# A change to a kernel

A Trainium2 kernel in Tile. Each change is traced through the code before it is run; then its result is given, and at the end why.

## The inputs

From the reference program:

~~~python
D_MODEL = 1024
BATCH = 1
SEQ = 1024
DEPTH = 2
DEC_BATCH = 8
DEC_SEQ = 16
PAST_LEN = 512
CHUNK = 64
A_WIDTH = 256
A_GROUPS = 4
A_GDIM = A_WIDTH // A_GROUPS
A_CHUNK = 128
B_HEADS = 4
B_DK = 64
B_DV = 64
B_KWIDTH = B_HEADS * B_DK
B_WIDTH = B_HEADS * B_DV
C_HEADS = 8
C_KV_HEADS = 2
C_REP = C_HEADS // C_KV_HEADS
C_HEAD_DIM = 64
C_WIDTH = C_HEADS * C_HEAD_DIM
C_KV_WIDTH = C_KV_HEADS * C_HEAD_DIM
WINDOW = 128
WIN_CHUNKS = WINDOW // CHUNK
CACHE_ROWS = min(WINDOW, PAST_LEN)
ROPE_DIM = C_HEAD_DIM // 4
ROPE_THETA = 500000.0
MIX_WIDTH = A_WIDTH + B_WIDTH + C_WIDTH
IN_SIZES = (A_WIDTH, A_WIDTH, A_WIDTH, B_KWIDTH, B_KWIDTH, B_WIDTH, B_WIDTH, C_WIDTH, C_KV_WIDTH, C_KV_WIDTH, C_WIDTH)
IN_WIDTH = sum(IN_SIZES)
DEEPNORM_ALPHA = (2 * DEPTH) ** 0.25
DEEPNORM_BETA = (8 * DEPTH) ** -0.25
LN_EPS = 1e-5
RMS_EPS = 1e-6
kernel_name = "hybrid_stream_gmlp_hgrn2_swa_step"
_drawn_inputs = setup_inputs
def setup_inputs(seed: int = 0) -> dict:
    key = jax.random.key(seed)
    ks = jax.random.split(key, 16)
    nrm = jax.random.normal
    f32 = jnp.float32
    return {
        "x_prompt": nrm(ks[0], (BATCH, SEQ, D_MODEL), f32),
        "x_sample": nrm(ks[1], (DEC_BATCH, DEC_SEQ, D_MODEL), f32),
        "cache_k": nrm(ks[2], (DEPTH, DEC_BATCH, CACHE_ROWS, C_KV_HEADS, C_HEAD_DIM), f32),
        "cache_v": nrm(ks[3], (DEPTH, DEC_BATCH, CACHE_ROWS, C_KV_HEADS, C_HEAD_DIM), f32),
        "state_hgrn": 0.5 * nrm(ks[4], (DEPTH, DEC_BATCH, B_HEADS, B_DK, B_DV), f32),
        "w_in": nrm(ks[5], (DEPTH, D_MODEL, IN_WIDTH), f32) * D_MODEL ** -0.5,
        "ln_v_g": 1.0 + 0.02 * nrm(ks[6], (DEPTH, A_WIDTH), f32),
        "ln_v_b": 0.02 * nrm(ks[7], (DEPTH, A_WIDTH), f32),
        "w_s": nrm(ks[8], (DEPTH, A_GROUPS, A_CHUNK, A_CHUNK), f32) * A_CHUNK ** -0.5,
        "b_s": 1.0 + 0.02 * nrm(ks[9], (DEPTH, A_GROUPS, A_CHUNK), f32),
        "lb_param": 0.1 * nrm(ks[10], (DEPTH, B_KWIDTH), f32),
        "norm_b_g": 1.0 + 0.02 * nrm(ks[11], (DEPTH, B_DV), f32),
        "sinks": 0.5 * nrm(ks[12], (DEPTH, C_HEADS), f32),
        "w_out": nrm(ks[13], (DEPTH, MIX_WIDTH, D_MODEL), f32) * (MIX_WIDTH ** -0.5) * DEEPNORM_BETA,
        "ln_g": 1.0 + 0.02 * nrm(ks[14], (DEPTH, D_MODEL), f32),
        "ln_b": 0.02 * nrm(ks[15], (DEPTH, D_MODEL), f32),
    }
def setup_inputs(seed=0):
    import zlib
    import numpy as np
    out = dict(_drawn_inputs(seed))
    spreads = {}
    factors = {'cache_k': 2.711,
     'state_hgrn': 2.893,
     'ln_v_g': 7.674,
     'ln_v_b': 7.883,
     'b_s': 27.216,
     'norm_b_g': 23.945,
     'sinks': 64.0}
    for name, (base, spread) in spreads.items():
        noise = np.random.default_rng([zlib.crc32(name.encode()), seed]).standard_normal(out[name].shape)
        drawn = base * np.exp(spread * noise) if base else spread * noise
        out[name] = __import__('jax').numpy.asarray(drawn.astype(out[name].dtype))
    for name, factor in factors.items():
        out[name] = (out[name] * factor).astype(out[name].dtype)
    return out
~~~

## The kernel

This version passes the check below.

~~~python
import numpy as np
from contextlib import ExitStack
import concourse.bass as bass
import concourse.tile as tile
from concourse import mybir
from concourse._compat import with_exitstack
F32 = mybir.dt.float32
F32R = mybir.dt.float32r
BF16 = mybir.dt.bfloat16
U32 = mybir.dt.uint32
AF = mybir.ActivationFunctionType
ALU = mybir.AluOpType
AX = mybir.AxisListType
PSUM = bass.MemoryType.PSUM
DRAM = bass.MemoryType.DRAM
DEPTH = 2
D = 1024
P = 128
CB = 256
ALPHA = float((2 * DEPTH) ** 0.25)
LN_EPS = 1e-5
RMS_EPS = 1e-6
TINY = float(2.0 ** -60)
NWST = 2
WDVE = (3,)
NB1 = 3
NC4 = 3
GROUPS = ((0, 1, 2), (3, 4, "s"), (5, 6, 7))
SG = 1
LEVELS = (32, 16, 8, 4)
_O = {}
_off = 0
for _n, _w in (("idn", 128), ("bo", 128), ("mAp", 128), ("mAs", 128), ("m4", 128), ("cos", 144), ("sin", 144),
               ("bo2", 2), ("par", 2), ("mh", 8), ("rmp", 128), ("rms", 128)):
    _O[_n] = (_off, _w)
    _off += _w
NCONST = _off
def _constants():
    c = np.zeros((128, NCONST), np.float32)
    def put(n, a):
        o, w = _O[n]
        c[:, o:o + w] = a
    j = np.arange(128)[:, None]
    i = np.arange(128)[None, :]
    put("idn", np.eye(128))
    put("bo", (j // 64 == i // 64))
    put("mAp", (j // 64 == i // 64) & (i // 8 > j // 8))
    put("mAs", (j // 16 == i // 16) & (i // 8 > j // 8))
    put("m4", (j // 8 == i // 8) & (i // 4 > j // 4))
    inv = np.power(500000.0, -np.arange(0, 16, 2) / 16.0).astype(np.float32)
    pos = np.concatenate([512 + np.tile(np.arange(16), 8), np.arange(1024)]).astype(np.float32)
    ang = (pos[:, None] * inv[None, :]).astype(np.float32).astype(np.float64)
    cos, sin = np.cos(ang), np.sin(ang)
    lay = lambda a: a.reshape(9, 128, 16).transpose(1, 0, 2).reshape(128, 144)
    put("cos", lay(np.concatenate([cos, cos], 1)))
    put("sin", lay(np.concatenate([-sin, sin], 1)))
    put("bo2", (j // 64 == np.arange(2)[None]) / 256.0)
    put("par", (j // 16 % 2 == np.arange(2)[None]))
    put("mh", -0.5)
    t = np.arange(128)
    put("rmp", (t % 64 != 0)[None])
    put("rms", (t % 16 != 0)[None])
    return c
@with_exitstack
def body(ctx: ExitStack, tc: tile.TileContext, A, O, cst):
    nc = tc.nc
    act, dve, pool, pe = nc.scalar, nc.vector, nc.gpsimd, nc.tensor
    kp = ctx.enter_context(tc.tile_pool(name="kp", bufs=1))
    sp = ctx.enter_context(tc.tile_pool(name="sp", bufs=1))
    ps_mm = ctx.enter_context(tc.tile_pool(name="ps_mm", bufs=2, space=PSUM))
    ps_ax = ctx.enter_context(tc.tile_pool(name="ps_ax", bufs=6, space=PSUM))
    dp = ctx.enter_context(tc.tile_pool(name="dp", bufs=1, space=DRAM))
    uid = [0]
    def T(tag, shape, bufs, dt=F32):
        uid[0] += 1
        return sp.tile(shape, dt, tag=tag, bufs=bufs, name=f"{tag}_{uid[0]}")
    def K(name, shape, dt=F32):
        return kp.tile(shape, dt, tag=name, name=name)
    def MM(shape):
        uid[0] += 1
        return ps_mm.tile(shape, F32, tag="mm", name=f"mm_{uid[0]}")
    def AXT(shape):
        uid[0] += 1
        return ps_ax.tile(shape, F32, tag="ax", name=f"ax_{uid[0]}")
    def copy(o, i):
        return act.activation(o, i, AF.Copy)
    rings = {}
    def acquire(tag, bufs, *writers):
        r = rings.setdefault(tag, [0, []])
        r[0] += 1
        k = r[0] - 1 - bufs
        if k >= 0:
            for w in writers:
                tc.add_manual_dep(w.ins, r[1][k].ins.name, mybir.DependencyInfo(
                    mybir.DependencyClass.NoSync, mybir.DependencyReason.SCHED_ONLY), reason="ring order")
    def release(tag, ins, n=1):
        rings[tag][1] += [ins] * n
    def tt(e, o, a, b, op):
        return e.tensor_tensor(o, a, b, op=op)
    def split(hi, lo, src, lo_eng):
        w = copy(hi, src)
        tt(lo_eng, lo, src, hi.bitcast(F32), ALU.subtract)
        return w
    ct = K("ct", [P, NCONST])
    nc.sync.dma_start(ct[:, 0:P], cst[:, 0:P])
    def C(n):
        o, w = _O[n]
        return ct[:, o:o + w]
    idn, bo, m4 = C("idn"), C("bo"), C("m4").bitcast(U32)
    bo2, par, mh = C("bo2"), C("par"), C("mh")
    cosT = C("cos").rearrange("p (t c) -> p t c", c=16)
    sinT = C("sin").rearrange("p (t c) -> p t c", c=16)
    mrow = K("mrow", [1, 320], BF16)
    dve.memset(mrow[:, 0:64], 1.0)
    dve.memset(mrow[:, 64:128], 0.0)
    dve.memset(mrow[:, 128:192], 1.0)
    dve.memset(mrow[:, 192:320], -1e30)
    m_lo, m_hi, m_neg = mrow[:, 0:128], mrow[:, 64:192], mrow[:, 192:320]
    sinkP = K("sinkP", [P, DEPTH, 8])
    nsinkP = K("nsinkP", [P, DEPTH, 8])
    sinkG = K("sinkG", [64, DEPTH, 2])
    sinkS = K("sinkS", [64, DEPTH, 2, 2])
    nsinkS = K("nsinkS", [64, DEPTH, 2, 2])
    lbt = K("lbt", [P, 2, DEPTH])
    lbm, lbe = K("lbm", [P, 2]), K("lbe", [P, 2, DEPTH])
    lbd, lb, lbo = K("lbd", [P, 2]), K("lb", [P, 2]), K("lbo", [P, 2])
    def params():
        nc.sync.dma_start(ct[:, P:], cst[:, P:])
        nc.sync.dma_start(sinkP.rearrange("p l h -> p (l h)"),
                          A["sinks"].rearrange("l h -> (l h)").partition_broadcast(P))
        dve.tensor_scalar(nsinkP, sinkP, -1.0, None, ALU.mult)
        for r in range(4):
            for l in range(DEPTH):
                nc.sync.dma_start(sinkG[r * 16:(r + 1) * 16, l, :].unsqueeze(2),
                                  A["sinks"][l].rearrange("(g r) -> g r", r=4)[:, r:r + 1].partition_broadcast(16))
        for b in range(2):
            dve.tensor_copy(sinkS[:, :, b, :], sinkG)
        dve.tensor_scalar(nsinkS, sinkS, -1.0, None, ALU.mult)
        for l in range(DEPTH):
            nc.sync.dma_start(lbt[:, :, l], A["lb_param"][l].rearrange("(q p) -> p q", p=P))
        tt(dve, lbm, lbt[:, :, 0], lbt[:, :, 1], ALU.max)
        tt(dve, lbe, lbt, lbm.unsqueeze(2).to_broadcast([P, 2, DEPTH]), ALU.subtract)
        act.activation(lbe, lbe, AF.Exp)
        tt(dve, lbd, lbe[:, :, 0], lbe[:, :, 1], ALU.add)
        dve.reciprocal(lbd, lbd)
        tt(dve, lb, lbe[:, :, 1], lbd, ALU.mult)
        dve.tensor_scalar(lbo, lb, -1.0, 1.0, ALU.mult, ALU.add)
    x1 = dp.tile([9 * P, D], F32, tag="x1", name="x1")
    def xrows(l, t):
        if l > 0:
            i = 0 if t == "s" else t + 1
            return x1[i * P:(i + 1) * P, :]
        return A["x_sample"].rearrange("b t d -> (b t) d") if t == "s" else A["x_prompt"][0, t * P:(t + 1) * P, :]
    def yrows(l, t):
        if l + 1 < DEPTH:
            i = 0 if t == "s" else t + 1
            return x1[i * P:(i + 1) * P, :]
        return O["y_sample"].rearrange("b t d -> (b t) d") if t == "s" else O["y_prompt"][0, t * P:(t + 1) * P, :]
    lay = {l: {} for l in range(DEPTH)}
    def setup_out(l):
        d = lay[l]
        for n, k in (("ln_g", "lng"), ("ln_b", "lnb")):
            d[k] = T(k, [P, D], 1)
            nc.sync.dma_start(d[k], A[n][l].partition_broadcast(P))
    def setup_b(l):
        d = lay[l]
        ng = T("ng", [P, 1], 2)
        for h in range(2):
            nc.sync.dma_start(ng[h * 64:(h + 1) * 64, :], A["norm_b_g"][l].unsqueeze(1))
        dve.tensor_scalar(ng, ng, 0.25, None, ALU.mult)
        S = T("S", [P, 2, 64], 2)
        acquire("S", 1, dve.memset(S, 0.0))
        d["ng"], d["S"] = ng, S
    def setup_a(l):
        d = lay[l]
        for n, k in (("ln_v_g", "vg"), ("ln_v_b", "vb")):
            d[k] = T(k, [P, 256], 1)
            nc.sync.dma_start(d[k], A[n][l].partition_broadcast(P))
        bsP, bsS = T("bsP", [P, 4], 2), T("bsS", [P, 4], 2)
        nc.sync.dma_start(bsP, A["b_s"][l].rearrange("g i -> i g"))
        for b in range(8):
            nc.sync.dma_start(bsS[b * 16:(b + 1) * 16, :], A["b_s"][l][:, 0:16].rearrange("g i -> i g"))
        d["bsP"], d["bsS"] = bsP, bsS
        d["raw"] = []
        raw = T("kvt", [P, 4, P], 1)
        acquire("kvt", 1, nc.sync.dma_start(raw, A["w_s"][l].rearrange("g i j -> i g j")))
        yield
        wsP, wsS = T("wsP", [P, 4, P], 1), T("wsS", [P, 4, P], 1)
        d["wsP"], d["wsS"] = wsP, wsS
        ps = AXT([P, 4, P])
        for g in range(4):
            tr = pe.transpose(ps[:, g, :], raw[:, g, :], idn)
        release("kvt", tr)
        copy(wsP, ps)
        dve.memset(wsP[64:128, :, 0:64], 0.0)
        raw = T("kvt", [P, 4, P], 1)
        acquire("kvt", 1, pool.memset(raw, 0.0))
        for b in range(8):
            s = slice(b * 16, (b + 1) * 16)
            nc.sync.dma_start(raw[s, :, s], A["w_s"][l][:, 0:16, 0:16].rearrange("g i j -> i g j"))
        yield
        ps = AXT([P, 4, P])
        for g in range(4):
            tr = pe.transpose(ps[:, g, :], raw[:, g, :], idn)
        release("kvt", tr)
        copy(wsS, ps)
    order = [(l, g) for l in range(DEPTH) for g in range(3)]
    IN_COLS = (2304, 1792, 2048, 1024, 768, 1280, 1536, 256, 2560, 2816, 0, 512)
    wlist = []
    for n, (l, g) in enumerate(order):
        for b, c in enumerate(IN_COLS):
            wlist.append((A["w_in"][l], c))
            if b == 2 and n > 0:
                wlist += [(A["w_out"][order[n - 1][0]], cb * CB) for cb in range(4)]
    wlist += [(A["w_out"][order[-1][0]], cb * CB) for cb in range(4)]
    wq = []
    wpos = [0]
    def issue_w():
        if wpos[0] >= len(wlist):
            return
        src, c0 = wlist[wpos[0]]
        wpos[0] += 1
        with tc.high_priority(offset=4000):
            wh, wl = T("wh", [P, 8, CB], 2, F32R), T("wl", [P, 8, CB], 2, F32R)
            for kk in range(4):
                st = T("wst", [P, 2, CB], NWST)
                nc.sync.dma_start(st, src[kk * 256:(kk + 1) * 256, c0:c0 + CB].rearrange("(k p) n -> p k n", p=P))
                split(wh[:, 2 * kk:2 * kk + 2, :], wl[:, 2 * kk:2 * kk + 2, :], st, dve if kk in WDVE else pool)
        wq.append((wh, wl))
    def next_w():
        w = wq.pop(0)
        issue_w()
        return w
    lanes = {"C": [], "B": [], "X": []}
    def step(name):
        lane = lanes[name]
        if lane:
            try:
                next(lane[0])
            except StopIteration:
                lane.pop(0)
                step(name) if name != "X" else None
    def drain(*names):
        while any(lanes[n] for n in names):
            for n in names:
                step(n)
    def tick():
        for n in ("C", "B", "X"):
            for _ in range(rate.get(n, 1)):
                step(n)
    rate = {}
    def prod(out, lh, ll, rh, rl):
        n = 0
        for a, b in ((lh, rh), (ll, rh), (lh, rl)):
            for k in range(8):
                pe.matmul(out, a(k), b(k), start=n == 0, stop=n == 23)
                n += 1
    def tok_major(w, x, tt_, evac):
        ps = MM([P, CB])
        prod(ps, lambda k: x[0][:, k, tt_ * P:(tt_ + 1) * P], lambda k: x[1][:, k, tt_ * P:(tt_ + 1) * P],
             lambda k: w[0][:, k, :], lambda k: w[1][:, k, :])
        evac(ps)
        tick()
    def feat_major(w, x, u, evac):
        ps = MM([P, 384])
        prod(ps, lambda k: w[0][:, k, u * P:(u + 1) * P], lambda k: w[1][:, k, u * P:(u + 1) * P],
             lambda k: x[0][:, k, :], lambda k: x[1][:, k, :])
        evac(ps)
        tick()
    def silu2(ps, n, out=None):
        t = T("tanh", [P, 384], 1)[:, 0:n]
        act.activation(t, ps, AF.Tanh, scale=0.5)
        out = t if out is None else out
        dve.scalar_tensor_tensor(out, t, 1.0, ps, ALU.add, ALU.mult)
        return out
    def rstd(out, var, eps):
        dve.tensor_scalar(out, var, eps, None, ALU.add)
        pool.tensor_tensor(out, out, mh[:, :out.shape[-1]], op=ALU.pow)
    kT = K("kT", [P, 4, 2, P], F32R)
    xh, xl = K("xh", [P, 8, 384], F32R), K("xl", [P, 8, 384], F32R)
    mixh, mixl = K("mixh", [P, 8, 384], F32R), K("mixl", [P, 8, 384], F32R)
    x, mix = (xh, xl), (mixh, mixl)
    def load_x(l, tiles):
        r = []
        for t in tiles:
            xr = T("xrow", [P, D], 3)
            nc.sync.dma_start(xr, xrows(l, t))
            r.append(xr)
        return r
    def build_x(xr, tl):
        for hf in range(2):
            ps = AXT([P, 4, P])
            for k in range(4):
                pe.transpose(ps[:, k, :], xr[:, (4 * hf + k) * P:(4 * hf + k + 1) * P], idn)
            o = (slice(None), slice(4 * hf, 4 * hf + 4), slice(tl * P, (tl + 1) * P))
            split(xh[o], xl[o], ps, dve)
    def rope(l, t, qk):
        ti = 0 if t == "s" else t + 1
        a, b = T("otmp", [P, 10, 16], 1), T("rot", [P, 10, 16], 1)
        cb = cosT[:, ti:ti + 1, :].to_broadcast([P, 10, 16])
        s0 = sinT[:, ti:ti + 1, 0:8].to_broadcast([P, 10, 8])
        s1 = sinT[:, ti:ti + 1, 8:16].to_broadcast([P, 10, 8])
        tt(dve, a, qk[:, :, 0:16], cb, ALU.mult)
        tt(dve, b[:, :, 0:8], qk[:, :, 8:16], s0, ALU.mult)
        tt(dve, b[:, :, 8:16], qk[:, :, 0:8], s1, ALU.mult)
        tt(dve, qk[:, :, 0:16], a, b, ALU.add)
        if t == "s":
            nc.sync.dma_start(O["new_k_sample"][l].rearrange("b t g d -> (b t) g d"), qk[:, 8:10, :])
        elif t == 7:
            nc.sync.dma_start(O["new_k_prompt"][l, 0], qk[:, 8:10, :])
    def qk_split(qk):
        qhl = T("c4", [P, 8, 2, 64], NC4, F32R)
        acquire("c4", NC4, split(qhl[:, :, 0, :], qhl[:, :, 1, :], qk[:, 0:8, :], dve))
        kd = T("kd", [P, 2, 2, 2, 64], 1, F32R)
        acquire("kd", 1, split(kd[:, :, 0], kd[:, :, 1], qk[:, 8:10, :].unsqueeze(2).to_broadcast([P, 2, 2, 64]), dve))
        return qhl, kd
    def k_transpose(kd):
        ps = AXT([P, 4, P])
        for c in range(4):
            tr = pe.transpose(ps[:, c, :], kd[:, c // 2, c % 2].rearrange("p a d -> p (a d)").bitcast(F32), idn)
        release("kd", tr)
        return ps
    def transposes(qhl, kd, slot, smp):
        copy(kT[:, :, slot, :], k_transpose(kd))
        qT = T("qT", [P, 8, P], 1, F32R)
        for hf in range(2):
            ps = AXT([P, 4, P])
            for h in range(4):
                tr = pe.transpose(ps[:, h, :], qhl[:, 4 * hf + h].rearrange("p a d -> p (a d)").bitcast(F32), idn)
            if smp:
                copy(qT.rearrange("p h t -> p (h t)").rearrange("p (b h i) -> p h b i", h=8, i=16)[:, 4 * hf:4 * hf + 4],
                     ps.rearrange("p h (b i) -> p h b i", i=16))
            else:
                copy(qT[:, 4 * hf:4 * hf + 4, :], ps)
        release("c4", tr)
        return qT
    def scores(l, t, g, qT):
        first, so = t == 0, t % 2
        sl = slice(so * P, (so + 1) * P) if first else slice(0, 256)
        m = T("sm", [P, 20], 12)
        mx, nM, rs, es, rc = (m[:, 4 * i:4 * i + 4] for i in range(5))
        pss = []
        for j in range(2):
            ps = AXT([P, 2, 256])
            pss.append(ps)
            for hh in range(2):
                for c in range(2):
                    kk = kT[:, 2 * g + c, so, :] if first else kT[:, 2 * g + c, :, :].rearrange("p s k -> p (s k)")
                    pe.matmul(ps[:, hh, sl], qT[:, 4 * g + 2 * j + hh, :], kk, start=hh + c == 0, stop=False)
            pe.matmul(ps[:, :, so * P + 64:so * P + 128], m_lo, m_neg, start=False, stop=first)
            if not first:
                pe.matmul(ps[:, :, (1 - so) * P:(1 - so) * P + 64], m_hi, m_neg, start=False, stop=True)
            dve.tensor_reduce(mx[:, 2 * j:2 * j + 2], ps[:, :, sl], AX.X, ALU.max)
        gs = slice(4 * g, 4 * g + 4)
        dve.scalar_tensor_tensor(nM, mx, -0.125, nsinkP[:, l, gs], ALU.mult, ALU.min)
        tt(dve, es, sinkP[:, l, gs], nM, ALU.add)
        pt = T("c4", [P, 4, 256], NC4)
        acquire("c4", NC4, *[act.activation(pt[:, h, sl], pss[h // 2][:, h % 2, sl], AF.Exp, bias=nM[:, h:h + 1],
                                            scale=0.125, accum_out=rs[:, h:h + 1]) for h in range(4)])
        act.activation(es, es, AF.Exp)
        tt(dve, es, es, rs, ALU.add)
        dve.reciprocal(rc, es)
        for h in range(4):
            dve.tensor_scalar(pt[:, h, sl], pt[:, h, sl], rc[:, h:h + 1], None, ALU.mult)
        return pt
    def p_transpose(pt, b, last):
        ps = AXT([P, 4, P])
        for h in range(4):
            tr = pe.transpose(ps[:, h, :], pt[:, h, b * P:(b + 1) * P], idn)
        ph, pl = T("php", [P, 4, P], 4, F32R), T("php", [P, 4, P], 4, F32R)
        acquire("php", 4, split(ph, pl, ps, dve))
        acquire("php", 4)
        if last:
            release("c4", tr)
        return ph, pl
    def attend(g, pso, vv, pp, first, last, oT):
        for n in range(2):
            mm = pe.matmul(pso.rearrange("p h t -> p (h t)"), vv[:, g].rearrange("p a d -> p (a d)"),
                           pp[n].rearrange("p h t -> p (h t)"), start=first and n == 0, stop=last and n == 1)
        release("php", mm, 2)
        if not last:
            return
        po = pso.rearrange("p (r two) t -> p r two t", two=2)
        tmp = T("otmp", [P, 2, P], 1)
        copy(tmp[0:64], po[64:128, :, 0, :])
        copy(tmp[64:128], po[0:64, :, 1, :])
        tt(dve, oT[0:64, 2 * g:2 * g + 2, :], po[0:64, :, 0, :], tmp[0:64], ALU.add)
        tt(dve, oT[64:128, 2 * g:2 * g + 2, :], po[64:128, :, 1, :], tmp[64:128], ALU.add)
    def lane_c(l, tiles, qks, vhl, vprev, vraw, oT):
        todo = [(tl, t) for tl, t in enumerate(tiles) if t != "s"]
        nt = len(todo)
        smp = nt < 3
        blocks = []
        for n, (tl, t) in enumerate(todo):
            for g in range(2):
                bs = [(1 - t % 2, vhl[tl - 1] if tl else vprev)] if t else []
                blocks.append((n, tl, t, g, bs + [(t % 2, vhl[tl])]))
        pre = qk_split(qks[todo[0][0]])
        yield
        qT = transposes(*pre, todo[0][1] % 2, False)
        yield
        pts, pps, pso = {}, {}, {}
        sgen = None
        for k in range(2 * len(blocks) + 4):
            u, ph = divmod(k, 2)
            if u >= 2 and u - 2 < len(blocks):
                n, tl, t, g, bs = blocks[u - 2]
                if ph == 0:
                    pso[u - 2] = AXT([P, 4, P])
                if ph < len(bs):
                    attend(g, pso[u - 2], bs[ph][1], pps.pop((u - 2, ph)), ph == 0, ph == len(bs) - 1,
                           oT[:, :, tl * P:(tl + 1) * P])
            if u >= 1 and u - 1 < len(blocks):
                bs = blocks[u - 1][4]
                if ph < len(bs):
                    pps[(u - 1, ph)] = p_transpose(pts[u - 1], bs[ph][0], ph == len(bs) - 1)
            if ph == 0 and u < len(blocks):
                n, tl, t, g, bs = blocks[u]
                pts[u] = scores(l, t, g, qT)
                if g == 0:
                    pre = qk_split(qks[todo[n + 1][0]]) if n + 1 < nt else (qk_split(qks[2]) if smp else None)
            if ph == 1 and u < len(blocks) and blocks[u][3] == 1:
                n = blocks[u][0]
                if n + 1 < nt:
                    qT = transposes(*pre, todo[n + 1][1] % 2, False)
                elif smp:
                    sgen = attn_sample(l, pre, oT[:, :, 2 * P:3 * P], vraw)
                    next(sgen)
            elif sgen is not None:
                next(sgen)
            yield
        if sgen is not None:
            yield from sgen
    def attn_sample(l, pre, oT, vown):
        qT = transposes(*pre, 1, True).rearrange("p h t -> p (h t)")
        ld = {}
        def load_k(bp):
            ckr = T("ckr", [P, 2, 2, 64], 1)
            nc.sync.dma_start(ckr.rearrange("p b g d -> p b (g d)"),
                              A["cache_k"][l, 2 * bp:2 * bp + 2].rearrange("b r g d -> r b (g d)"))
            return ckr
        def load_v(bp):
            cvr = T("cvr", [P, 4, 64], 1)
            nc.sync.dma_start(cvr.rearrange("p (b g) d -> p b (g d)", b=2),
                              A["cache_v"][l, 2 * bp:2 * bp + 2].rearrange("b r g d -> r b (g d)"))
            vnr = T("vnr", [16, 4, 64], 1)
            for b in range(2):
                r0 = (2 * bp + b) * 16
                nc.sync.dma_start(vnr[:, 2 * b:2 * b + 2, :].rearrange("p g d -> p (g d)"), vown[r0:r0 + 16, :])
            return cvr, vnr
        def k_split(ckr, b):
            kdc = T("kd", [P, 2, 2, 2, 64], 1, F32R)
            acquire("kd", 1, split(kdc[:, :, 0], kdc[:, :, 1], ckr[:, b].unsqueeze(2).to_broadcast([P, 2, 2, 64]), dve))
            return kdc
        ckr = load_k(0)
        yield
        psn = AXT([64, 8, 2, 16])
        for b in range(8):
            for g in range(2):
                for c in range(2):
                    pe.matmul(psn[:, b, g, :], qT[:, b * 128 + g * 64:b * 128 + g * 64 + 64],
                              kT[:, 2 * g + c, 1, b * 16:(b + 1) * 16], start=c == 0, stop=c == 1)
        sn = T("sn", [64, 16, 16], 1)
        copy(sn, psn.rearrange("p b g k -> p (b g) k"))
        mxn = T("mxn", [64, 16], 1)
        dve.tensor_reduce(mxn, sn, AX.X, ALU.max)
        kd = k_split(ckr, 0)
        yield
        kTc, pts, pcs, vs = {}, {}, {}, {}
        NB = 4
        for k in range(2 * NB + 6):
            u, ph = divmod(k, 2)
            if ph == 0 and 0 <= u - 3 < NB:
                bp = u - 3
                vc, vn, pc, pw = pcs.pop(bp)
                pso = AXT([P, 4, 64])
                for n in range(4):
                    vv = vc[:, n].rearrange("p a d -> p (a d)")
                    vw = vn[:, n].rearrange("p a d -> p (a d)")
                    for q, (a, b) in enumerate(((vv, pc[:, 0, n]), (vv, pc[:, 1, n]), (vw, pw[:, 0, n]),
                                                (vw, pw[:, 1, n]))):
                        mm = pe.matmul(pso[:, n, :], a, b, start=q == 0, stop=q == 3)
                release("php", mm, 4)
                po = pso.rearrange("p (b g) (r two t) -> p b (g r) two t", b=2, two=2, t=16)
                tmp = T("otmp", [P, 2, 4, 16], 1)
                for b in range(2):
                    bs = slice((2 * bp + b) * 16, (2 * bp + b + 1) * 16)
                    copy(tmp[0:64, b], po[64:128, b, :, 0, :])
                    copy(tmp[64:128, b], po[0:64, b, :, 1, :])
                    tt(dve, oT[0:64, :, bs], po[0:64, b, :, 0, :], tmp[0:64, b], ALU.add)
                    tt(dve, oT[64:128, :, bs], po[64:128, b, :, 1, :], tmp[64:128, b], ALU.add)
            if ph == 0 and 0 <= u - 2 < NB:
                bp = u - 2
                pt = pts.pop(bp)
                psc = AXT([P, 4, 64])
                for n in range(4):
                    pe.transpose(psc[:, n, :], pt[:, n, 0:128], idn[0:64, 0:64])
                psw = AXT([16, 4, 64])
                for n in range(4):
                    tr = pe.transpose(psw[:, n, :], pt[:, n, 128:144], idn[0:64, 0:64])
                release("c4", tr)
                cvr, vnr = vs.pop(bp)
                vc = T("php", [P, 4, 2, 64], 4, F32R)
                acquire("php", 4, split(vc[:, :, 0, :], vc[:, :, 1, :], cvr, dve))
                vn = T("php", [16, 4, 2, 64], 4, F32R)
                acquire("php", 4, split(vn[:, :, 0, :], vn[:, :, 1, :], vnr, dve))
                pc = T("php", [P, 2, 4, 64], 4, F32R)
                acquire("php", 4, split(pc[:, 0], pc[:, 1], psc, dve))
                pw = T("php", [16, 2, 4, 64], 4, F32R)
                acquire("php", 4, split(pw[:, 0], pw[:, 1], psw, dve))
                pcs[bp] = (vc, vn, pc, pw)
            if ph == 0 and 0 <= u - 1 < NB:
                bp = u - 1
                ps = AXT([64, 4, P])
                for b in range(2):
                    for g in range(2):
                        q0 = (2 * bp + b) * 128 + g * 64
                        for c in range(2):
                            mm = pe.matmul(ps[:, 2 * b + g, :], qT[:, q0:q0 + 64], kTc[bp][:, b, 2 * g + c, :],
                                           start=c == 0, stop=c == 1)
                release("c4", mm)
                m = T("sm", [64, 24], 12)
                mx, nM, rs, es, dn, rc = (m[:, 4 * i:4 * i + 4] for i in range(6))
                sk = sinkS[:, l].rearrange("p b g -> p (b g)")
                dve.tensor_reduce(mx, ps, AX.X, ALU.max)
                tt(dve, mx, mx, mxn[:, 4 * bp:4 * bp + 4], ALU.max)
                dve.scalar_tensor_tensor(nM, mx, -0.125, nsinkS[:, l].rearrange("p b g -> p (b g)"), ALU.mult, ALU.min)
                tt(dve, es, sk, nM, ALU.add)
                act.activation(es, es, AF.Exp)
                pt = T("c4", [64, 4, 144], NC4)
                nb = nM.unsqueeze(2)
                w0 = dve.scalar_tensor_tensor(pt[:, :, 0:128], ps, 0.125, nb.to_broadcast([64, 4, 128]), ALU.mult,
                                              ALU.add)
                w1 = dve.scalar_tensor_tensor(pt[:, :, 128:144], sn[:, 4 * bp:4 * bp + 4, :], 0.125,
                                              nb.to_broadcast([64, 4, 16]), ALU.mult, ALU.add)
                acquire("c4", NC4, w0, w1)
                act.activation(pt, pt, AF.Exp)
                dve.tensor_reduce(rs, pt, AX.X, ALU.add)
                tt(dve, dn, rs, es, ALU.add)
                dve.reciprocal(rc, dn)
                tt(dve, pt, pt, rc.unsqueeze(2).to_broadcast([64, 4, 144]), ALU.mult)
                pts[bp] = pt
                vs[bp] = load_v(bp)
            if u < NB:
                if ph == 0:
                    kTc[u] = T("c4", [P, 2, 4, P], NC4, F32R)
                wr = copy(kTc[u][:, ph], k_transpose(kd))
                if ph == 0:
                    acquire("c4", NC4, wr)
                    kd = k_split(ckr, 1)
                    if u + 1 < NB:
                        ckr = load_k(u + 1)
                elif u + 1 < NB:
                    kd = k_split(ckr, 0)
            yield
    def blk(a, s):
        return a.rearrange("p c (n s) -> p c n s", s=s)
    def dv(a, dl, base=0):
        o = {1: 256, 2: 448, 3: 576}[dl] - base
        return a[:, o:o + 64 * (4 - dl)].rearrange("p (c n s) -> p c n s", c=2, s=4 - dl)
    def hpre(t, tl, q2, kk, G):
        sl = slice(tl * P, (tl + 1) * P)
        smp = t == "s"
        levels = LEVELS[2:] if smp else LEVELS
        nl = len(levels)
        CH = 16 if smp else 64
        Gt, qt, kt = G[:, :, sl], q2[:, :, sl], kk[:, :, sl]
        X, F = T("X", [P, 4, 2, P], 1), T("F", [P, 640], 1)
        QG, D0 = (T(k, [P, 2, P], 1) for k in ("EG", "D0"))
        KD = F[:, 0:256].rearrange("p (c t) -> p c t", c=2)
        gl = blk(Gt, CH)[:, :, :, CH - 1:CH]
        tt(dve, F[:, 0:256].rearrange("p (c n s) -> p c n s", c=2, s=CH), gl.to_broadcast([P, 2, P // CH, CH]),
           blk(Gt, CH), ALU.subtract)
        g4, q4, k4 = blk(Gt, 4), blk(qt, 4), blk(kt, 4)
        for dl in (1, 2, 3):
            tt(dve, dv(F, dl), g4[:, :, :, dl:], g4[:, :, :, 0:4 - dl], ALU.subtract)
        act.activation(F, F, AF.Exp)
        act.activation(QG, Gt, AF.Exp)
        EG = T("egl", [P, 2, P // CH], 2)
        dve.tensor_copy(EG, blk(QG, CH)[:, :, :, CH - 1])
        xw = []
        for li, s in enumerate(levels):
            gv, xv = blk(Gt, 2 * s), blk(X[:, li], 2 * s)
            M = gv[:, :, :, s - 1:s].to_broadcast([P, 2, P // (2 * s), s])
            xw.append(tt(dve, xv[:, :, :, 0:s], M, gv[:, :, :, 0:s], ALU.subtract))
            xw.append(tt(dve, xv[:, :, :, s:], gv[:, :, :, s:], M, ALU.subtract))
        acquire("X", 1, *xw)
        act.activation(X[:, 0:nl], X[:, 0:nl], AF.Exp)
        tt(pool, KD, kt, KD, ALU.mult)
        for li, s in enumerate(levels):
            xv = blk(X[:, li], 2 * s)
            tt(pool, xv[:, :, :, 0:s], xv[:, :, :, 0:s], blk(kt, 2 * s)[:, :, :, 0:s], ALU.mult)
            tt(dve, xv[:, :, :, s:], xv[:, :, :, s:], blk(qt, 2 * s)[:, :, :, s:], ALU.mult)
        tt(pool, D0, qt, kt, ALU.mult)
        for dl in (1, 2, 3):
            tt(pool, dv(F, dl), dv(F, dl), k4[:, :, :, 0:4 - dl], ALU.mult)
            tt(dve, dv(F, dl), dv(F, dl), q4[:, :, :, dl:], ALU.mult)
        tt(pool, QG, qt, QG, ALU.mult)
        return X, F, D0, EG, QG, KD
    def lane_b(l, tiles, q2, kk, G, zb, vts):
        d = lay[l]
        hs = [(h, slice((h % 2) * 64, (h % 2) * 64 + 64), h // 2) for h in range(4)]
        pre = hpre(tiles[0], 0, q2, kk, G)
        fin = None
        yield
        for tl, t in enumerate(tiles):
            X, F, D0, EG, QG, KD = pre
            smp = t == "s"
            vt = vts[tl]
            sl = slice(tl * P, (tl + 1) * P)
            pst = AXT([P, 4, P])
            for c in range(2):
                pe.transpose(pst[:, c, :], KD[:, c, :], idn)
                pe.transpose(pst[:, 2 + c, :], vt[:, c * P:(c + 1) * P], idn)
            kvt = T("kvt", [P, 4, P], 1)
            acquire("kvt", 1, copy(kvt, pst))
            KDt, vT = kvt[:, 0:2, :].rearrange("p c t -> p (c t)"), kvt[:, 2:4, :]
            i8 = 0 if smp else 2
            psA = [AXT([P, 2, 2, P]) for _ in range(2)]
            def xx(h, li, s):
                return X[(h % 2) * 64:(h % 2) * 64 + 64, li, h // 2, s]
            for c in range(2):
                for lv in range(2):
                    for u in range(2):
                        f = xx(2 * c + u, i8 + lv, slice(0, P))
                        mm = pe.matmul(psA[u][:, c, lv, :], f, f, start=True, stop=True)
            if not smp:
                for h in range(4):
                    for a in range(4):
                        j, i = slice(32 * a, 32 * a + 16), slice(32 * a + 16, 32 * a + 32)
                        pe.matmul(psA[h % 2][j, h // 2, 0, i], xx(h, 1, j), xx(h, 1, i), start=True, stop=True)
                    for a in range(2):
                        j, i = slice(64 * a, 64 * a + 32), slice(64 * a + 32, 64 * a + 64)
                        mm = pe.matmul(psA[h % 2][j, h // 2, 0, i], xx(h, 0, j), xx(h, 0, i), start=True, stop=True)
            release("X", mm)
            AT = T("AT", [P, 4, P], 1)
            mA = C("mAs" if smp else "mAp")
            for u in range(2):
                au = AT.rearrange("p (c u) t -> p u c t", u=2)[:, u]
                tt(dve, au, psA[u][:, :, 0, :], mA.unsqueeze(1).to_broadcast([P, 2, P]), ALU.mult)
                dve.copy_predicated(au, m4.unsqueeze(1).to_broadcast([P, 2, P]), psA[u][:, :, 1, :])
            if fin is not None:
                fin()
            yield
            psd, pse = AXT([P, 2, P]), AXT([P, 384])
            pe.matmul(psd, bo, D0, start=True, stop=True)
            pe.matmul(pse, bo, F[:, 256:640], start=True, stop=True)
            dirc = T("t1b", [P, 2, P], NB1)
            v4, dd4 = blk(vT, 4), blk(dirc, 4)
            tt(dve, dirc, psd, vT, ALU.mult)
            for dl in (1, 2, 3):
                tt(dve, dv(F, dl), dv(pse, dl, 256), v4[:, :, :, 0:4 - dl], ALU.mult)
            for dl in (1, 2, 3):
                tt(pool, dd4[:, :, :, dl:4], dd4[:, :, :, dl:4], dv(F, dl), ALU.add)
            if smp:
                st = T("X", [P, 8, 2, 64], 1)
                sld = []
                for b in range(8):
                    ld = nc.sync.dma_start(st[:, b], A["state_hgrn"][l, b].rearrange("(c u) k v -> (u k) c v", u=2))
                    sld.append(ld)
                acquire("X", 1, *sld)
            yield
            pso = AXT([P, 2, P])
            for h, hp, c in hs:
                pe.matmul(pso[hp, c, :], vt[:, h * 64:(h + 1) * 64], AT[:, h, :], start=c == 0, stop=False)
            if smp:
                for b in range(8):
                    bs = slice(b * 16, (b + 1) * 16)
                    for h, hp, c in hs:
                        pe.matmul(pso[hp, c, bs], st[hp, b, c, :], QG[hp, c, bs], start=False, stop=b == 7 and c == 1)
                vm = F[:, 0:512].rearrange("p (u c) -> p u c", u=2)
                for u in range(2):
                    dve.tensor_scalar(vm[:, u, :], vt, par[:, u:u + 1], None, ALU.mult)
            else:
                psks = []
                for ch in range(2):
                    psk = AXT([P, 2, 64])
                    psks.append(psk)
                    rows = slice(64 * ch, 64 * ch + 64)
                    for h, hp, c in hs:
                        mk = pe.matmul(psk[hp, c, :], KDt[rows, h * 64:(h + 1) * 64], vt[rows, h * 64:(h + 1) * 64],
                                  start=True, stop=True)
                release("kvt", mk)
                def inter(ch):
                    cs = slice(64 * ch, 64 * ch + 64)
                    S = d["S"]
                    for h, hp, c in hs:
                        pe.matmul(pso[hp, c, cs], S[hp, c, :], QG[hp, c, cs], start=False, stop=ch == 1 and c == 1)
                    Sn = T("S", [P, 2, 64], 2)
                    for c in range(2):
                        up = dve.scalar_tensor_tensor(Sn[:, c, :], S[:, c, :], EG[:, c, ch:ch + 1],
                                                      psks[ch][:, c, :], ALU.mult, ALU.add)
                    if t == 7 and ch == 1:
                        release("S", up)
                    d["S"] = Sn
                inter(0)
            yield
            if smp:
                for q in range(4):
                    psk = AXT([P, 2, 2, 64])
                    for b2 in range(2):
                        b = 2 * q + b2
                        rows = slice(32 * q, 32 * q + 32)
                        for h, hp, c in hs:
                            mk = pe.matmul(psk[hp, b2, c, :], KDt[rows, h * 64:(h + 1) * 64],
                                           vm[rows, b2, h * 64:(h + 1) * 64], start=True, stop=True)
                    for b2 in range(2):
                        b = 2 * q + b2
                        for c in range(2):
                            up = dve.scalar_tensor_tensor(st[:, b, c, :], st[:, b, c, :], EG[:, c, b:b + 1],
                                                          psk[:, b2, c, :], ALU.mult, ALU.add)
                release("X", up)
                release("kvt", mk)
                for b in range(8):
                    nc.sync.dma_start(O["new_hgrn_sample"][l, b].rearrange("(c u) k v -> (u k) c v", u=2), st[:, b])
            else:
                inter(1)
                if t == 7:
                    nc.sync.dma_start(O["new_hgrn_prompt"][l, 0].rearrange("(c u) k v -> (u k) c v", u=2), d["S"])
            o = T("t1b", [P, 2, P], NB1)
            tt(dve, o, pso, dirc, ALU.add)
            sq = T("t1b", [P, 2, P], NB1)
            tt(dve, sq, o, o, ALU.mult)
            if tl < 2:
                pre = hpre(tiles[tl + 1], tl + 1, q2, kk, G)
            yield
            psm = AXT([P, 4])
            for c in range(2):
                pe.matmul(psm[:, 2 * c:2 * c + 2], sq[:, c, :], bo2, start=True, stop=True)
            r4 = T("sm", [P, 4], 12)
            rstd(r4, psm, RMS_EPS)
            rx = T("t1b", [P, 4, 64], NB1)
            dve.tensor_copy(rx, r4.unsqueeze(2).to_broadcast([P, 4, 64]))
            yield
            def fin(o=o, rx=rx, sl=sl):
                psr = AXT([P, 2, P])
                for c in range(2):
                    pe.transpose(psr[:, c, :], rx[:, 2 * c:2 * c + 2, :].rearrange("p h v -> p (h v)"), idn)
                tt(dve, o, psr, o, ALU.mult)
                dve.scalar_tensor_tensor(o, o, d["ng"][:, 0:1], zb[:, :, sl], ALU.mult, ALU.mult)
                split(mix[0][:, 2:4, sl], mix[1][:, 2:4, sl], o, pool)
        yield
        fin()
    def lane_a(l, g, v3, u3):
        d = lay[l]
        runs = [(0, 2, "P"), (2, 3, "S")] if g == SG else [(0, 3, "P")]
        for q in range(2):
            ps = AXT([P, 2, 3, 64])
            for a, b, m in runs:
                for e in range(2):
                    gg = 2 * q + e
                    pe.matmul(ps[:, e, a:b, :], d["ws" + m][:, gg, :], v3[:, a:b, gg * 64:(gg + 1) * 64],
                              start=True, stop=True)
            for a, b, m in runs:
                for e in range(2):
                    gg = 2 * q + e
                    cs = slice(gg * 64, (gg + 1) * 64)
                    dve.scalar_tensor_tensor(u3[:, a:b, cs], ps[:, e, a:b, :], d["bs" + m][:, gg:gg + 1], u3[:, a:b, cs],
                                             ALU.add, ALU.mult)
        yield
        yield
        for c in range(2):
            ps = AXT([P, 384])
            for tl in range(3):
                pe.transpose(ps[:, tl * P:(tl + 1) * P], u3[:, tl, c * P:(c + 1) * P], idn)
            split(mix[0][:, c, :], mix[1][:, c, :], ps, dve)
    def out_proj(l, tiles):
        d = lay[l]
        if "lng" not in d:
            setup_out(l)
        ys = load_x(l, tiles)
        sts = [T("lst", [P, 4, 6], 3) for _ in tiles]
        for cb in range(4):
            w = next_w()
            for tl, t in enumerate(tiles):
                cs = slice(cb * CB, (cb + 1) * CB)
                def ev(ps):
                    dve.scalar_tensor_tensor(ys[tl][:, cs], ys[tl][:, cs], ALPHA, ps, ALU.mult, ALU.add)
                    dve.bn_stats(sts[tl][:, cb, :], ys[tl][:, cs])
                    if cb == 3:
                        out_norm(l, t, ys[tl], sts[tl])
                tok_major(w, mix, tl, ev)
    def out_norm(l, t, y, st):
        d = lay[l]
        mv = T("sm", [P, 4], 12)
        dve.bn_aggr(mv[:, 0:2], st.rearrange("p a b -> p (a b)"))
        rstd(mv[:, 2:3], mv[:, 1:2], LN_EPS)
        dve.scalar_tensor_tensor(y, y, mv[:, 0:1], d["lng"], ALU.subtract, ALU.mult)
        dve.scalar_tensor_tensor(y, y, mv[:, 2:3], d["lnb"], ALU.mult, ALU.add)
        nc.sync.dma_start(yrows(l, t), y)
    ctx.enter_context(tc.manual_schedule(engines={mybir.EngineType.PE}))
    xrs = load_x(0, GROUPS[0])
    issue_w()
    params()
    pending = None
    vprev = None
    for tl in range(3):
        build_x(xrs[tl], tl)
    for n, (l, g) in enumerate(order):
        tiles = GROUPS[g]
        if g == 0:
            setup_b(l)
        d = lay[l]
        qks = [T("qk", [P, 10, 64], 3) for _ in tiles]
        vhl = [T("vhl", [P, 2, 2, 64], 4, F32R) if t != "s" else None for t in tiles]
        vraw = T("vraw", [P, 128], 1) if g > 0 else None
        w = next_w()
        for tl, t in enumerate(tiles):
            def ev(ps):
                dve.tensor_copy(qks[tl][:, 8:10, :], ps[:, 0:128].rearrange("p (g d) -> p g d", g=2))
                v = ps[:, 128:256].rearrange("p (g d) -> p g d", g=2)
                if t != "s":
                    split(vhl[tl][:, :, 0, :], vhl[tl][:, :, 1, :], v, dve)
                if t in ("s", 7):
                    copy(vraw, ps[:, 128:256])
                    dst = O["new_v_sample"][l].rearrange("b t g d -> (b t) (g d)") if t == "s" else \
                        O["new_v_prompt"][l, 0].rearrange("r g d -> r (g d)")
                    nc.sync.dma_start(dst, vraw)
            tok_major(w, x, tl, ev)
        for qb in range(2):
            w = next_w()
            for tl, t in enumerate(tiles):
                def ev(ps):
                    copy(qks[tl][:, 4 * qb:4 * qb + 4, :], ps.rearrange("p (h d) -> p h d", h=4))
                    if qb == 1:
                        rope(l, t, qks[tl])
                tok_major(w, x, tl, ev)
        drain("B", "X")
        oT = T("oT", [P, 4, 384], 1)
        lanes["C"].append(lane_c(l, tiles, qks, vhl, vprev, vraw, oT))
        vprev = vhl[2] if g != SG else vhl[1]
        if pending is not None:
            out_proj(*pending)
        if g == 0:
            lanes["X"].append(setup_a(l))
        fr, q2, kk, G, zb = (T("t3k", [P, 2, 384], 5) for _ in range(5))
        w = next_w()
        for u in range(2):
            feat_major(w, x, u, lambda ps: copy(fr[:, u, :], ps))
        act.activation(fr, fr, AF.Sigmoid)
        if l > 0:
            for u in range(2):
                dve.tensor_scalar(fr[:, u, :], fr[:, u, :], lbo[:, u:u + 1], lb[:, u:u + 1], ALU.mult, ALU.add)
        dve.tensor_scalar(kk, fr, -1.0, 1.0, ALU.mult, ALU.add)
        dve.tensor_scalar(fr, fr, 1.0, TINY, ALU.min, ALU.max)
        act.activation(fr, fr, AF.Ln)
        for u in range(2):
            for tl, t in enumerate(tiles):
                ts = slice(tl * P, (tl + 1) * P)
                dve.tensor_tensor_scan(G[:, u, ts], C("rms" if t == "s" else "rmp"), fr[:, u, ts], 0.0, ALU.mult, ALU.add)
        w = next_w()
        for u in range(2):
            feat_major(w, x, u, lambda ps: silu2(ps, 384, q2[:, u, :]))
        vts = [T("vt", [P, 256], 3) for _ in range(3)]
        w = next_w()
        for tl in range(3):
            tok_major(w, x, tl, lambda ps: copy(vts[tl], ps))
        lanes["B"].append(lane_b(l, tiles, q2, kk, G, zb, vts))
        w = next_w()
        for u in range(2):
            feat_major(w, x, u, lambda ps: silu2(ps, 384, zb[:, u, :]))
        v3 = T("t3k", [P, 3, 256], 5)
        w = next_w()
        mv = T("sm", [P, 3, 2], 12)
        for tl in range(3):
            def ev(ps):
                copy(v3[:, tl, :], ps)
                st = T("sm", [P, 6], 12)
                dve.bn_stats(st, v3[:, tl, :])
                dve.bn_aggr(mv[:, tl, :], st)
            tok_major(w, x, tl, ev)
        rs = T("sm", [P, 3], 12)
        rstd(rs, mv[:, :, 1], LN_EPS)
        for tl in range(3):
            dve.tensor_scalar(v3[:, tl, :], v3[:, tl, :], mv[:, tl, 0:1], rs[:, tl:tl + 1], ALU.subtract, ALU.mult)
        tt(pool, v3, v3, d["vg"].unsqueeze(1).to_broadcast([P, 3, 256]), ALU.mult)
        tt(pool, v3, v3, d["vb"].unsqueeze(1).to_broadcast([P, 3, 256]), ALU.add)
        if g == SG:
            nc.sync.dma_start(O["new_sgu_v_sample"][l].rearrange("b t c -> (b t) c"), v3[:, 2, :])
        drain("C")
        for cb in range(2):
            w = next_w()
            for u in range(2):
                c = 2 * cb + u
                def ev(ps):
                    z = silu2(ps, 384)
                    y = oT[:, c, :]
                    dve.scalar_tensor_tensor(y, y, 0.5, z, ALU.mult, ALU.mult)
                    split(mix[0][:, 4 + c, :], mix[1][:, 4 + c, :], y, pool)
                feat_major(w, x, u, ev)
        nxt = order[n + 1] if n + 1 < len(order) else None
        if nxt:
            xrs = load_x(nxt[0], GROUPS[nxt[1]])
        u3 = T("oT", [P, 3, 256], 1)
        w = next_w()
        for tl in range(3):
            tok_major(w, x, tl, lambda ps: copy(u3[:, tl, :], ps))
        drain("X")
        w = next_w()
        for tl in range(3):
            def ev(ps):
                z = silu2(ps, 256)
                dve.scalar_tensor_tensor(u3[:, tl, :], u3[:, tl, :], 0.5, z, ALU.mult, ALU.mult)
            tok_major(w, x, tl, ev)
            if nxt:
                build_x(xrs[tl], tl)
        lanes["X"].append(lane_a(l, g, v3, u3))
        pending = (l, tiles)
    drain("B", "X")
    out_proj(*pending)
_INS = ["x_prompt", "x_sample", "cache_k", "cache_v", "state_hgrn", "w_in", "ln_v_g", "ln_v_b", "w_s", "b_s",
        "lb_param", "norm_b_g", "sinks", "w_out", "ln_g", "ln_b"]
_OUTS = [("y_prompt", (1, 1024, 1024)), ("y_sample", (8, 16, 1024)), ("new_k_prompt", (2, 1, 128, 2, 64)),
         ("new_v_prompt", (2, 1, 128, 2, 64)), ("new_hgrn_prompt", (2, 1, 4, 64, 64)),
         ("new_k_sample", (2, 8, 16, 2, 64)), ("new_v_sample", (2, 8, 16, 2, 64)),
         ("new_hgrn_sample", (2, 8, 4, 64, 64)), ("new_sgu_v_sample", (2, 8, 16, 256))]
def kernel(**inputs):
    import concourse.bacc as bacc
    from concourse.bass_utils import run_bass_kernel_spmd
    nc = bacc.Bacc("TRN2", target_bir_lowering=False, num_devices=1)
    arrays, A, O = {}, {}, {}
    for n in _INS:
        a = np.ascontiguousarray(inputs[n])
        arrays[f"in_{n}"] = a
        A[n] = nc.dram_tensor(f"in_{n}", a.shape, mybir.dt.from_np(a.dtype), kind="ExternalInput").ap()
    arrays["in_const"] = _constants()
    cst = nc.dram_tensor("in_const", (128, NCONST), F32, kind="ExternalInput").ap()
    for n, s in _OUTS:
        O[n] = nc.dram_tensor(f"out_{n}", s, F32, kind="ExternalOutput").ap()
    with tile.TileContext(nc, schedule_with_timeline_sim=True) as tc:
        body(tc, A, O, cst)
    r = run_bass_kernel_spmd(nc, [arrays], core_ids=[0])
    return tuple(r.results[0][f"out_{n}"] for n, _ in _OUTS)
~~~

## The check

Each version is built for the chip and then run in the instruction-level simulator with its race detector on. The run must end, and the outputs must be finite and agree with the reference within bounds. A version can fail by a data race, a semaphore race, a deadlock, NaN or inf, wrong values, a read of memory that it has not written, or a refusal by the build. The simulator fills memory that was never written with NaN and refuses most reads of bytes that still belong to an earlier tile. Tile gives a tile its slot at its first write; tiles of one tag take their slots in the order in which the code first writes them, while other ready work may be reordered; a deadlock over slots is found when the kernel is built. The race detector takes semaphore waits and drains, with what follows from them, as order. Queue order serves between TensorE's matmuls and transposes, except in the row-tile case below; on another engine it does not order a compute instruction's write after an earlier compute instruction's read, whatever the distance. It also counts as data races, when nothing orders them, two engines on one PSUM bank and 32-partition quadrant, reads included; two matmuls from different row tiles of one tiling mode into one bank and quadrant; and two Pool instructions in which different Q7 cores both read or both write the same 16 partitions, the cores being counted from each operand's start partition. A wait on an engine's compute instruction covers its earlier compute instructions. Most reads of SBUF or PSUM bytes last written under another tensor's name are refused, padding included.

## Change 1, to the kernel above

~~~diff
--- before.py
+++ after.py
@@ -25,6 +25,10 @@
 WDVE = (3,)
 NB1 = 3
 NC4 = 3
+EVP = 0
+NMM = 2
+BST = 3
+NAX = 6
 GROUPS = ((0, 1, 2), (3, 4, "s"), (5, 6, 7))
 SG = 1
 LEVELS = (32, 16, 8, 4)
@@ -67,8 +71,8 @@
     act, dve, pool, pe = nc.scalar, nc.vector, nc.gpsimd, nc.tensor
     kp = ctx.enter_context(tc.tile_pool(name="kp", bufs=1))
     sp = ctx.enter_context(tc.tile_pool(name="sp", bufs=1))
-    ps_mm = ctx.enter_context(tc.tile_pool(name="ps_mm", bufs=2, space=PSUM))
-    ps_ax = ctx.enter_context(tc.tile_pool(name="ps_ax", bufs=6, space=PSUM))
+    ps_mm = ctx.enter_context(tc.tile_pool(name="ps_mm", bufs=NMM, space=PSUM))
+    ps_ax = ctx.enter_context(tc.tile_pool(name="ps_ax", bufs=NAX, space=PSUM))
     dp = ctx.enter_context(tc.tile_pool(name="dp", bufs=1, space=DRAM))
     uid = [0]
     def T(tag, shape, bufs, dt=F32):
@@ -185,6 +189,7 @@
         raw = T("kvt", [P, 4, P], 1)
         acquire("kvt", 1, nc.sync.dma_start(raw, A["w_s"][l].rearrange("g i j -> i g j")))
         yield
+        yield
         wsP, wsS = T("wsP", [P, 4, P], 1), T("wsS", [P, 4, P], 1)
         d["wsP"], d["wsS"] = wsP, wsS
         ps = AXT([P, 4, P])
@@ -198,7 +203,8 @@
         for b in range(8):
             s = slice(b * 16, (b + 1) * 16)
             nc.sync.dma_start(raw[s, :, s], A["w_s"][l][:, 0:16, 0:16].rearrange("g i j -> i g j"))
-        yield
+        for _ in range(3):
+            yield
         ps = AXT([P, 4, P])
         for g in range(4):
             tr = pe.transpose(ps[:, g, :], raw[:, g, :], idn)
@@ -210,7 +216,7 @@
     for n, (l, g) in enumerate(order):
         for b, c in enumerate(IN_COLS):
             wlist.append((A["w_in"][l], c))
-            if b == 2 and n > 0:
+            if b == 5 and n > 0:
                 wlist += [(A["w_out"][order[n - 1][0]], cb * CB) for cb in range(4)]
     wlist += [(A["w_out"][order[-1][0]], cb * CB) for cb in range(4)]
     wq = []
@@ -259,13 +265,15 @@
         ps = MM([P, CB])
         prod(ps, lambda k: x[0][:, k, tt_ * P:(tt_ + 1) * P], lambda k: x[1][:, k, tt_ * P:(tt_ + 1) * P],
              lambda k: w[0][:, k, :], lambda k: w[1][:, k, :])
-        evac(ps)
+        with tc.high_priority(offset=EVP):
+            evac(ps)
         tick()
     def feat_major(w, x, u, evac):
         ps = MM([P, 384])
         prod(ps, lambda k: w[0][:, k, u * P:(u + 1) * P], lambda k: w[1][:, k, u * P:(u + 1) * P],
              lambda k: x[0][:, k, :], lambda k: x[1][:, k, :])
-        evac(ps)
+        with tc.high_priority(offset=EVP):
+            evac(ps)
         tick()
     def silu2(ps, n, out=None):
         t = T("tanh", [P, 384], 1)[:, 0:n]
@@ -764,7 +772,7 @@
             for tl in range(3):
                 pe.transpose(ps[:, tl * P:(tl + 1) * P], u3[:, tl, c * P:(c + 1) * P], idn)
             split(mix[0][:, c, :], mix[1][:, c, :], ps, dve)
-    def out_proj(l, tiles):
+    def out_proj(l, tiles, bl=None):
         d = lay[l]
         if "lng" not in d:
             setup_out(l)
@@ -772,6 +780,8 @@
         sts = [T("lst", [P, 4, 6], 3) for _ in tiles]
         for cb in range(4):
             w = next_w()
+            if cb == BST and bl is not None:
+                lanes["B"].append(bl)
             for tl, t in enumerate(tiles):
                 cs = slice(cb * CB, (cb + 1) * CB)
                 def ev(ps):
@@ -829,8 +839,6 @@
         oT = T("oT", [P, 4, 384], 1)
         lanes["C"].append(lane_c(l, tiles, qks, vhl, vprev, vraw, oT))
         vprev = vhl[2] if g != SG else vhl[1]
-        if pending is not None:
-            out_proj(*pending)
         if g == 0:
             lanes["X"].append(setup_a(l))
         fr, q2, kk, G, zb = (T("t3k", [P, 2, 384], 5) for _ in range(5))
@@ -855,7 +863,11 @@
         w = next_w()
         for tl in range(3):
             tok_major(w, x, tl, lambda ps: copy(vts[tl], ps))
-        lanes["B"].append(lane_b(l, tiles, q2, kk, G, zb, vts))
+        bl = lane_b(l, tiles, q2, kk, G, zb, vts)
+        if pending is not None:
+            out_proj(*pending, bl)
+        else:
+            lanes["B"].append(bl)
         w = next_w()
         for u in range(2):
             feat_major(w, x, u, lambda ps: silu2(ps, 384, zb[:, u, :]))
@@ -877,7 +889,9 @@
         tt(pool, v3, v3, d["vb"].unsqueeze(1).to_broadcast([P, 3, 256]), ALU.add)
         if g == SG:
             nc.sync.dma_start(O["new_sgu_v_sample"][l].rearrange("b t c -> (b t) c"), v3[:, 2, :])
-        drain("C")
+        while lanes["C"]:
+            step("C")
+            step("B")
         for cb in range(2):
             w = next_w()
             for u in range(2):
~~~

### Trace

1. Hunks in order.
 - Constants `EVP=0, NMM=2, BST=3, NAX=6` are added, and the PSUM pools take 2 and 6, the same banks as before.
 - `setup_a` gets one more yield before its first transposes and two more before the second (tags `kvt`, `wsP`, `wsS`).
 - `wlist` places the four `w_out` blocks after `b == 5` instead of `b == 2`.
 - `evac(ps)` is wrapped in `high_priority(offset=0)` in both product helpers.
 - `out_proj` takes `bl` and appends it to lane B at `cb == 3`.
 - The call to `out_proj` moves from before `fr` to after the `vts` products.
 - `drain("C")` becomes a loop that steps C and B.

2. Weight order. `next_w` pops strictly by position. The consumers in an iteration are now: k/v (2304), two q blocks (1792, 2048), `fr` (1024), `q2` (768), `vts` (1280), four of `out_proj`, then `zb` (1536). `IN_COLS[3:6]` is 1024, 768, 1280, so the insertion after b=5 matches. At n=0 there is neither an insertion nor a call. The last four still feed the final `out_proj(*pending)`. Each pop issues one more block into `wh`/`wl` with 2 slots, as before. The sequence agrees.

3. Does `mix` survive until the later `out_proj`? Its writers are lane A (chunks 0:2), `fin` (2:4) and the gate `ev` (4:8). Lane A and B of n-1 are finished by `drain("B", "X")` at n, before the call. The gate writes of n come after lane C's loop, which follows the call. Only `fin` of the new B lane could come early. Lane B segments: 1 is `hpre`; tile 0 takes 2 to 6, tile 1 takes 7 to 11, tile 2 takes 12 to 16, and 17 is the last `fin`. The first `fin` is in segment 7. At `cb == 3` there are three `tok_major` ticks, so segments 1 to 3 run inside `out_proj`. None writes `mix`.

4. Does `fin` read `zb` before it is written? After segment 3, the `zb` u=0 evacuation comes, then segment 4, then the u=1 evacuation, then segment 5. Segment 7 arrives in the v3 ticks, with both halves written. At n=0 the lane is appended after `vts`, so even segment 1 follows the first half. Segments 1 to 5 read `q2`, `kk`, `G`, `vts`, all written before `out_proj`. `lane_b` is a generator, so building it early runs nothing.

5. `kvt` has one slot, shared by `setup_a` and lane B. With g=0, lane X gets `setup_a` before `fr`. Ticks: `fr` 2, `q2` 2, `vts` 3, seven in all. X step 1 loads raw; 2 is empty; 3 transposes, releases and fills the second raw; 4 and 5 are empty; 6 transposes, releases and ends. It ends at tick 6, and lane B is appended after tick 7 at the earliest, with its `kvt` in segment 2. The two uses do not interleave, so `rings["kvt"][1][k]` always exists. At n=3 the earlier B lane was drained first. `d["vg"]` and `d["vb"]` are set in X step 1, before v3. The old `vg`, `wsP` and `wsS` were last read by lane work of n=2, which is drained.

6. `acquire("S", 1, ...)` in `setup_b(1)` at the top of n=3 indexes `r[1][0]`, and that entry is appended only in segment 15 of n=2's B lane (`t == 7 and ch == 1`). Has it been traced? B steps in n=2: 3 in `out_proj`, 2 in `zb`, 3 in v3, those of the C loop, 4 gates, 3 u3, 3 last: at least 18. Segment 15 is passed, so no index error. The memset then follows `up` in order.

7. The C loop: `step("B")` on an empty lane does nothing. `step("C")` pops on StopIteration, and its recursion finds an empty list. The loop ends.

8. PSUM slots, PE being in program order. A cycle needs more than six `ax` tiles live at once, the later tile being first written included. B holds `pso` and two `psks` from segment 4 to 5: three. C holds one `pso` across ph 0 to 1, and `scores` holds two `pss`: 3+1+2 = 6. In the sample part `psc` and `psw` are both live: 3+1+2 = 6 at most. B segment 2 has two `psA` after `pst` is copied, plus C's one. X holds nothing across a yield. Six is reached, never exceeded, and every releasing reader stands earlier in the code.

9. SBUF tags. `t3k` (5): `fr`, `kk`, `G`, `q2`, `zb` fill five; v3 takes `fr`'s after the scans. The previous group's are all read before the drain. `oT` (1): the old u3 is last read in lane A, drained before lane C starts, and the new u3 follows the gates. `xrow` (3): n's rows are consumed by `build_x` at the end of n-1, then `ys`, then the next `xrs`. `t1b` (3) at `rx`: `o`, `rx` live, two. `sm` (12): `mv` spans the v3 ticks with 3 `st` and a few from B, C and `rs`, under 12. `c4`, `php`, `kd` belong to lane C alone, whose own order is unchanged. `lng`/`lnb` for layer 1 are set at n=4, after the reads of n=3.

10. `x1` in DRAM. Rows of tiles 0-2 are written at n=1 and read by `load_x(1, ...)` at the end of n=2. Tiles 3, 4, s are written at n=2 and read at n=3; tiles 5-7 are written at n=3 and read at n=4. Each write precedes its read in the code, so the dependency is recorded.

11. `high_priority(offset=0)`: an existing call uses the same keyword with 4000. Its body is not printed. A changed priority could reorder ready work only, and the recorded dependencies remain. PE is under manual schedule.

12. Same-bank races: no new matmul, operand or row tile appears. `psA[u]` still separates row halves by `h % 2`, and each bank's reuse waits for its reader.

13. Weighing. No fault was found. The riskiest new access is `fin`'s read of `zb` and write of `mix` from a lane started inside `out_proj`; it is closed by `if cb == BST` with BST=3, which allows three segments against the seven needed. Next is the `ax` count at exactly six. The forecast is that the version passes.

Verdict before the run: it passes the check (chance of passing: 88 in 100).

### Result

The version passed the check.

## Why change 1 passed

A near version read memory that it had not written, or went out of bounds:

~~~text
RuntimeError: Attempt to read data for sbuf tensor t3k_383_2589 (id: 281) accessed memory that's potentially conflicting with
  - t3k_166_1186 (line 80, id: 141)
~~~

From that version to this one:

~~~diff
--- before.py
+++ after.py
@@ -28,5 +28,5 @@
 EVP = 0
 NMM = 2
-BST = 2
+BST = 3
 NAX = 6
 GROUPS = ((0, 1, 2), (3, 4, "s"), (5, 6, 7))
~~~

The tightest place is the distance between the start of lane B and the writes of `zb`. `bl` is built before `zb` is filled and is started inside `out_proj` by `if cb == BST and bl is not None:`. Its seventh segment runs tile 0's `fin`, which reads both halves through `zb[:, :, sl]`. Each product writes its half in `evac(ps)` and only then calls `tick()`.

With `BST = 3`, three ticks remain in `out_proj`, so segments 1 to 3 run there. Segment 4 follows the `u=0` half of `zb`, segment 5 follows the `u=1` half, and segment 7 comes at the second `v3` tick.

With `BST = 2`, six segments run in `out_proj`. The seventh then runs in the tick after the `u=0` half, so `fin` is issued before the `u=1` half is written. `zb` already has its `t3k` slot through its first half, while the other half still belongs to an older tile. The message fits: a read of `t3k_383_2589` meets bytes of `t3k_166_1186`. The number after the tag is the kernel's `uid` counter: counted through the code, 383 is `zb` of n=1 and 166 is `v3` of n=0. The deciding rule is the checker's: most reads of bytes last written under another tile's name are refused. Tile's dependencies follow program order and cannot supply a write issued later.

On a chip. No chip run of this version is shown, and a pass in the simulator leaves that open.

The trace in hindsight. The forecast was right. Steps 3 and 4 decided it: three segments in `out_proj`, `fin` in segment 7, both `zb` halves written by segment 5. Step 13 names this as the riskiest access.

Step 3 is false in "17 is the last `fin`": segment 17 only reaches the `yield` after the loop, and the last `fin()` runs in segment 18. Step 5 is false in "The old `vg`, `wsP` and `wsS` were last read by lane work of n=2": `vg` is last read in the main body, by `tt(pool, v3, v3, d["vg"]...)`. Step 8 is false in "two `psks` from segment 4 to 5: three": `inter(0)` reads `psks[0]` within segment 4, so only `pso` and `psks[1]` are held across that yield, and the sums 3+1+2 = 6, with the "exactly six" of step 13, are at least one too high. None of these changes the verdict.

Step 9's "under 12" rested on "a few" uncounted tiles. Step 11 rested on the body of `high_priority`, which is not printed. The pass settles both for this build.

To carry over. When a generator lane is started earlier, count its segments against the ticks up to the last write of the bytes it reads in each tile; a tile filled in halves is ready for a reader of both halves only after the last half, and here one tick too early reads another tile's bytes.
